# Gated linear recurrence plus short convolution block with RMS norms and projections

A Trainium2 kernel in Tile, and a series of changes to it. Each change is traced through the code, then its result is given.

Five token tiles are transposed on TensorE and split by ScalarE and VectorE into `xh` and `xl`, covering 560 token columns in 16 slices of 128 contraction rows. Each projection runs three matmuls per slice with weights streamed through the `raw`, `wh` and `wl` tags, which have four slots each. Eight heads alternate with eight convolution blocks of 128 channels, and the generator `attend` is resumed from `tick()` inside `projh`, so recurrence work falls between projection matmuls. The output projection then splits `mixf` in the same way, transposes the result back and adds the residual. Four PSUM pools of 3, 2, 1 and 2 one-bank tiles fill the eight banks; the start-up calls on `V`, `A`, `G` and `T` are issued through `_InOrder`, which keeps program order per engine, and after the names are reset data dependencies and slots order the work.

## The inputs

The reference program's inputs, by name, type and shape:

~~~text
x_prompt: float32 [1, 512, 2048]
x_sample: float32 [8, 4, 2048]
state_hgrn: float32 [1, 8, 8, 128, 128]
state_conv: float32 [1, 8, 2, 1024]
meta_tokens: float32 [16, 2048]
w_in: float32 [1, 2048, 8192]
conv_w: float32 [1, 3, 1024]
lb_param: float32 [1, 1024]
hgrn_norm_w: float32 [1, 128]
w_out: float32 [1, 2048, 2048]
pre_norm_w: float32 [1, 2048]
post_norm_w: float32 [1, 2048]
~~~

## The kernel

This version passes the check below.

~~~python
from contextlib import ExitStack
import concourse.bass as bass
import concourse.tile as tile
from concourse import mybir
from concourse.masks import make_identity
from concourse._compat import with_exitstack
F32 = mybir.dt.float32
F32R = mybir.dt.float32r
I32 = mybir.dt.int32
U8 = mybir.dt.uint8
AF = mybir.ActivationFunctionType
ALU = mybir.AluOpType
PSUM = bass.MemoryType.PSUM
P = 128
D = 2048
KT = D // P
SEQ = 512
NM = 16
NB = 8
TS = 4
NS = NB * TS
H = 8
LS = NM
L0 = NM + NS
TOK = NM + NS + SEQ
NOUT = NS + SEQ
HALF = L0 + SEQ // 2
W = SEQ // 2
MS = SEQ
EPS = 1e-6
FLOOR = 1e-30
KC = 8
LEVELS = (1, 2, 4, 8, 16, 32, 64)
KI = (0, 2, 1, 3)
QI = (2, 0, 3, 1)
EARLY = 7
class _InOrder:
    def __init__(self, tc, eng):
        self.tc, self.eng = tc, eng
    def __getattr__(self, name):
        op = getattr(self.eng, name)
        return lambda *a, **k: self.tc.keep_in_program_order(op(*a, **k))
@with_exitstack
def hymba_kernel(
    ctx: ExitStack,
    tc: tile.TileContext,
    x_prompt, x_sample, state_hgrn, state_conv, meta_tokens, w_in, conv_w, lb_param,
    hgrn_norm_w, w_out, pre_norm_w, post_norm_w, masks, bmask,
    y_prompt, y_sample, ns_hgrn_p, ns_conv_p, ns_hgrn_s, ns_conv_s,
):
    nc = tc.nc
    V, A, G, T = (_InOrder(tc, e) for e in (nc.vector, nc.scalar, nc.gpsimd, nc.tensor))
    const = ctx.enter_context(tc.tile_pool(name="const", bufs=1))
    wpool = ctx.enter_context(tc.tile_pool(name="wpool", bufs=1))
    mixp = ctx.enter_context(tc.tile_pool(name="mixp", bufs=1))
    ps_mm = ctx.enter_context(tc.tile_pool(name="ps_mm", bufs=3, space=PSUM))
    ps_lv = ctx.enter_context(tc.tile_pool(name="ps_lv", bufs=2, space=PSUM))
    ps_o = ctx.enter_context(tc.tile_pool(name="ps_o", bufs=1, space=PSUM))
    ps_tr = ctx.enter_context(tc.tile_pool(name="ps_tr", bufs=2, space=PSUM))
    xin = ExitStack()
    xpool = xin.enter_context(tc.tile_pool(name="xpool", bufs=1, side="right"))
    xh = xpool.tile([P, KT, TOK], F32R, name="xh")
    xl = xpool.tile([P, KT, TOK], F32R, name="xl")
    mixf = mixp.tile([P, KT, NOUT], F32, name="mixf")
    flat = mixf.rearrange("p e t -> p (e t)")
    pre = ExitStack()
    xr = pre.enter_context(tc.tile_pool(name="xr", bufs=1))
    XT = [(0, 96), (96, 200), (200, HALF), (HALF, HALF + P), (HALF + P, TOK)]
    xraw = [xr.tile([b - a, D], F32, name=f"xraw{i}") for i, (a, b) in enumerate(XT)]
    def load_x(i):
        a, b = XT[i]
        if i == 0:
            nc.sync.dma_start(xraw[0][L0:b], x_prompt[0, 0:b - L0])
            nc.sync.dma_start(wpr, pre_norm_w[0].rearrange("(r c) -> r c", c=P))
            nc.sync.dma_start(xraw[0][0:NM], meta_tokens)
            nc.sync.dma_start(xraw[0][LS:L0], x_sample.rearrange("b t d -> (b t) d"))
        else:
            nc.sync.dma_start(xraw[i], x_prompt[0, a - L0:b - L0])
    wts = {}
    raws = {}
    w2d = w_in[0]
    cols = [g * 1024 + i * P for i in range(H) for g in (1, 0, 2, 3, 5, 6, 4, 7)]
    nld = npr = 0
    def load_to(n):
        nonlocal nld
        while nld < min(n, len(cols) + KT):
            i = nld
            nld += 1
            src, c0 = (w2d, cols[i]) if i < len(cols) else (w_out[0], (i - len(cols)) * P)
            raws[i] = []
            for kc in range(KT // KC):
                raw = wpool.tile([P, KC, P], F32, name=f"raw_{i}_{kc}", tag="raw", bufs=4)
                nc.sync.dma_start(
                    raw,
                    src[kc * KC * P:(kc + 1) * KC * P, c0:c0 + P].rearrange("(k p) e -> p k e", p=P),
                )
                raws[i].append(raw)
    def prep_chunk(i, kc, sub):
        raw = raws[i][kc]
        wh = wpool.tile([P, KC, P], F32R, name=f"wh_{i}_{kc}", tag="wh", bufs=4)
        wl = wpool.tile([P, KC, P], F32R, name=f"wl_{i}_{kc}", tag="wl", bufs=4)
        A.copy(wh, raw)
        sub.tensor_tensor(wl, raw, wh.bitcast(F32), op=ALU.subtract)
        wts.setdefault(i, []).append((wh, wl))
    def prep_to(n):
        nonlocal npr
        load_to(n)
        while npr < min(n, len(cols) + KT):
            for kc in range(KT // KC):
                prep_chunk(npr, kc, V)
            raws.pop(npr)
            npr += 1
    ident = const.tile([P, P], F32, name="ident")
    make_identity(nc, ident)
    epst = const.tile([P, 1], F32, name="epst")
    V.memset(epst, EPS)
    mask = const.tile([P, 8, W], U8, name="mask")
    bm = const.tile([3 * NS, NB], F32, name="bm")
    cst = const.tile([P, 8, 18], F32, name="cst")
    lbp = xr.tile([8, P], F32, name="lbp")
    wpr = xr.tile([16, P], F32, name="wpr")
    rest = const.tile([32, P], F32, name="rest")
    V.memset(rest, 0.0)
    load_x(0)
    load_x(1)
    load_x(2)
    load_to(1)
    load_to(2)
    load_x(3)
    load_x(4)
    nc.sync.dma_start(lbp, lb_param[0].rearrange("(r c) -> r c", c=P))
    nc.sync.dma_start(rest[0:24], conv_w[0].rearrange("j (r c) -> (j r) c", c=P))
    nc.sync.dma_start(rest[24:25], hgrn_norm_w)
    scr = flat[0:NB * 2, 3 * D:3 * D + 1024]
    nc.sync.dma_start(scr, state_conv[0].rearrange("b j c -> (b j) c"))
    maskf = flat[:, 2 * D:2 * D + 1024].rearrange("p (l c) -> p l c", c=P)
    nc.sync.dma_start(maskf, masks)
    nc.sync.dma_start(bm, bmask)
    par = const.tile([P, P], F32, name="par")
    wpre = par[:, 0:16]
    lb = par[:, 32:40]
    oml = par[:, 40:48]
    hnw = par[:, 88:89]
    A.activation(par[:, 127:128], epst, AF.Sqrt)
    warm = ps_mm.tile([P, SEQ], F32, name="warm", tag="mm")
    for _ in range(8):
        T.matmul(warm[:, 0:P], ident, ident, start=True, stop=True)
    pt = ps_o.tile([P, SEQ], F32, name="pt_pre", tag="o")
    def cw(j, c):
        return par[:, 64 + j * 8 + c:64 + j * 8 + c + 1]
    def rsq(s, ss, n, p, scale):
        z = const.tile([P, 4], F32, name="rsq_z", tag="rsq_z", bufs=3)[:p, 0:n]
        u = const.tile([P, 4], F32, name="rsq_u", tag="rsq_u", bufs=3)[:p, 0:n]
        A.activation(s, ss, AF.Sqrt, bias=epst[0:p], scale=scale)
        V.tensor_scalar(z, ss, -0.5 * scale, -0.5 * EPS, op0=ALU.mult, op1=ALU.add)
        V.reciprocal(s, s)
        V.tensor_tensor(u, s, s, op=ALU.mult)
        V.tensor_tensor(u, u, z, op=ALU.mult)
        V.scalar_tensor_tensor(s, u, 1.5, s, op0=ALU.add, op1=ALU.mult)
    ssp = const.tile([P, 2, 5], F32, name="ssp")
    rst = const.tile([P, 5], F32, name="rst")
    ones = xpool.tile([P, P], F32, name="ones")
    rB = xpool.tile([P, TOK], F32, name="rB")
    r2B = xpool.tile([P, TOK], F32, name="r2B")
    V.memset(ones, 1.0)
    V.memset(ssp, 1.0)
    junk, junk2 = flat[:, 0:D // 2], flat[:, D:D + D // 2]
    def norm_x(i):
        n = XT[i][1] - XT[i][0]
        x = xraw[i]
        A.activation(junk[:n], x[:, 0:D // 2], AF.Square, accum_out=ssp[:n, 0, i:i + 1])
        V.scalar_tensor_tensor(junk2[:n], x[:, D // 2:D], 1.0, x[:, D // 2:D], op0=ALU.mult,
                               op1=ALU.mult, accum_out=ssp[:n, 1, i:i + 1])
    def scales(tiles):
        c0, c1 = XT[tiles[0]][0], XT[tiles[-1]][1]
        n = max(XT[i][1] - XT[i][0] for i in tiles)
        sl = slice(tiles[0], tiles[-1] + 1)
        ss, r = ssp[:n, 0, sl], rst[:n, sl]
        V.tensor_tensor(ss, ss, ssp[:n, 1, sl], op=ALU.add)
        rsq(r, ss, len(tiles), n, 1.0 / D)
        dgs = []
        for i in tiles:
            n = XT[i][1] - XT[i][0]
            dg = xr.tile([n, n], F32, name=f"dg{i}")
            V.tensor_scalar(dg, ident[0:n, 0:n], rst[:n, i:i + 1], None, op0=ALU.mult)
            dgs.append(dg)
        pr = ps_o.tile([P, SEQ], F32, name=f"pr{tiles[0]}", tag="o")
        def spread_():
            for i, dg in zip(tiles, dgs):
                a, b = XT[i]
                T.matmul(pr[:, a - c0:b - c0], ones[0:b - a], dg, start=True, stop=True)
            A.activation(rB[:, c0:c1], pr[:, 0:c1 - c0], AF.Copy)
            A.activation(r2B[:, c0:c1], pr[:, 0:c1 - c0], AF.Square)
        return spread_
    def turn_x(tiles, k):
        c0, c1 = XT[tiles[0]][0], XT[tiles[-1]][1]
        pool, tag = ((ps_tr, "tr"), (ps_lv, "lv"))[k % 2]
        pt = pool.tile([P, SEQ], F32, name=f"xt{tiles[0]}_{k}", tag=tag)[:, 0:c1 - c0]
        for i in tiles:
            a, b = XT[i]
            T.transpose(pt[:, a - c0:b - c0], xraw[i][:, k * P:(k + 1) * P], ident[0:b - a, 0:b - a])
        A.activation(xh[:, k, c0:c1], pt, AF.Identity, scale=wpre[:, k:k + 1])
        V.scalar_tensor_tensor(xl[:, k, c0:c1], pt, wpre[:, k:k + 1], xh[:, k, c0:c1].bitcast(F32),
                               op0=ALU.mult, op1=ALU.subtract)
    side = {"gen": None, "every": 0, "n": 0}
    def start(gen, every):
        side.update(gen=gen, every=every, n=0)
    def tick():
        side["n"] += 1
        if side["gen"] is not None and side["n"] % side["every"] == 0:
            if next(side["gen"], 0) == 0:
                side["gen"] = None
    def mmtile(n, lo, hf):
        c0, c1 = ((lo, HALF), (HALF, TOK))[hf]
        return ps_mm.tile([P, SEQ], F32, name=f"mm{n}_{hf}", tag="mm")[:, 0:c1 - c0], c0, c1
    def mmk(n, out, k):
        o, c0, c1 = out
        wh, wl = (t[:, k % KC, :] for t in wts[n][k // KC])
        T.matmul(o, wh, xh[:, k, c0:c1], start=(k == 0), stop=False)
        T.matmul(o, wh, xl[:, k, c0:c1], start=False, stop=False)
        T.matmul(o, wl, xh[:, k, c0:c1], start=False, stop=(k == KT - 1))
    def projh(n, lo, hf):
        out = mmtile(n, lo, hf)
        for k in range(KT):
            mmk(n, out, k)
            tick()
        if hf:
            wts.pop(n)
        return out[0]
    def pieces(hf, o, lo, q_order=False):
        e, od = (W, 0) if q_order else (0, W)
        base = HALF if hf else lo
        def part(c, n, off, rev):
            return o[:, c - base:c - base + n], rB[:, c:c + n], off, rev
        if hf == 0:
            return part(lo, L0 - lo, MS, 0), part(L0, P, e, 0), part(L0 + P, P, od, 1)
        return part(HALF, P, e + P, 0), part(HALF + P, P, od + P, 1)
    def dst(t, off, n, rev):
        r = t[:, off:off + n]
        return r[:, ::-1] if rev else r
    T.transpose(pt[:, 0:16], wpr, ident[0:16, 0:16])
    V.tensor_copy(wpre, pt[:, 0:16])
    norm_x(0)
    for k in range(KT):
        turn_x((0, 1), k)
        if k == 10:
            prep_chunk(0, 0, G)
        if k == 14:
            prep_chunk(0, 1, G)
    f0 = mmtile(0, 0, 0)
    for k in range(4):
        turn_x((2,), k)
    for k in range(KT):
        mmk(0, f0, k)
        if k + 4 < KT:
            turn_x((2,), k + 4)
    prep_chunk(1, 0, V)
    norm_x(1)
    prep_chunk(1, 1, G)
    norm_x(2)
    npr = 2
    q0 = mmtile(1, LS, 0)
    for k in range(8):
        mmk(1, q0, k)
    spread_ = scales((0, 1, 2))
    for k in range(8, KT):
        if k == 9:
            spread_()
        if k >= 10:
            turn_x((3, 4), k - 10)
        mmk(1, q0, k)
    f1 = mmtile(0, 0, 1)
    for k in range(KT):
        mmk(0, f1, k)
        if k + 6 < KT:
            turn_x((3, 4), k + 6)
    norm_x(3)
    norm_x(4)
    scales((3, 4))()
    V, A, G, T = nc.vector, nc.scalar, nc.gpsimd, nc.tensor
    T.transpose(pt[:, 32:40], lbp, ident[0:8, 0:8])
    V.tensor_copy(lb, pt[:, 32:40])
    lbm = const.tile([P, 8], F32, name="lbm")
    lbe = const.tile([P, 8], F32, name="lbe")
    V.tensor_tensor(lbm, lb, lb, op=ALU.max)
    V.tensor_tensor(lbm, lb, lbm, op=ALU.subtract)
    A.activation(lbe, lbm, AF.Sigmoid)
    A.activation(lbm, lbm, AF.Sigmoid, scale=-1.0)
    V.reciprocal(lbm, lbm)
    V.tensor_tensor(lbe, lbe, lbm, op=ALU.mult)
    V.reciprocal(lbm, lbe)
    V.tensor_tensor(lbe, lbe, lbm, op=ALU.mult)
    V.tensor_tensor(lb, lbe, lbe, op=ALU.subtract)
    V.tensor_scalar(oml, lb, -1.0, 1.0, op0=ALU.mult, op1=ALU.add)
    V.tensor_copy(mask[:, :, 0:P], maskf)
    V.tensor_copy(mask[:, :, P:W], maskf)
    cbuf = const.tile([P, 8, 16], F32, name="cbuf")
    def small_rest():
        pt = ps_o.tile([P, SEQ], F32, name="pt_rest", tag="o")
        T.transpose(pt[:, 0:32], rest, ident[0:32, 0:32])
        V.tensor_copy(par[:, 64:96], pt[:, 0:32])
        for c in range(8):
            T.transpose(pt[:, 128 + c * 16:144 + c * 16], scr[:, c * P:(c + 1) * P], ident[0:16, 0:16])
        V.tensor_copy(cbuf.rearrange("p c r -> p (c r)"), pt[:, 128:256])
    first = {(0, 0): f0[0], (1, 0): q0[0], (0, 1): f1[0]}
    pre.close()
    convp = xin.enter_context(tc.tile_pool(name="convp", bufs=1, side="right"))
    att = ExitStack()
    work = att.enter_context(tc.tile_pool(name="work", bufs=1))
    a_t = work.tile([P, 2 * W + P], F32, name="a_t")
    as_t = work.tile([NS, NS], F32, name="as_t")
    q_m = work.tile([P, NB * 36], F32, name="q_m")
    ssq = work.tile([P, 5], F32, name="ssq")
    for t in (a_t, as_t, q_m):
        G.memset(t, 0.0)
    G.memset(ssq, 1.0)
    def tl(name, n, bufs=1, p=P, dt=F32, pool=None):
        return (pool or work).tile([p, n], dt, name=name, tag=name, bufs=bufs)
    def pairs(t, m):
        return (t[:, 0:2 * (m + W)].rearrange("p (two s) -> p two s", two=2)[:, :, 0:W]
                .rearrange("p two (n q) -> p n two q", q=2 * m)[:, :, :, 0:m])
    def halves(t, m):
        return t.rearrange("p (n two m) -> p n two m", two=2, m=m)
    def spread(t, n, m):
        return t.rearrange("p two (n o) -> p n two o", o=1).to_broadcast([P, n, 2, m])
    def head(h, n0):
        f = tl("f", 640)
        kb = tl("kb", 640)
        prep_to(n0 + 2)
        for hf in range(2):
            o = first[n0, hf] if (n0, hf) in first else projh(n0, 0, hf)
            for src, r, off, rev in pieces(hf, o, 0):
                V.tensor_tensor(dst(f, off, src.shape[-1], rev), src, r, op=ALU.mult)
        fu, ku = f[:, 0:TOK], kb[:, 0:TOK]
        A.activation(ku, fu, AF.Sigmoid, scale=-1.0)
        A.activation(fu, fu, AF.Sigmoid)
        V.tensor_scalar(fu, fu, oml[:, h:h + 1], lb[:, h:h + 1], op0=ALU.mult, op1=ALU.add)
        V.tensor_scalar(fu, fu, FLOOR, None, op0=ALU.max)
        V.tensor_scalar(ku, ku, oml[:, h:h + 1], None, op0=ALU.mult)
        prep_to(n0 + 3)
        q = tl("q", 640)
        for hf in range(2):
            o = first[n0 + 1, hf] if (n0 + 1, hf) in first else projh(n0 + 1, LS, hf)
            for src, r, off, rev in pieces(hf, o, LS, True):
                V.tensor_tensor(dst(q, off, src.shape[-1], rev), src, r, op=ALU.mult)
        prep_to(n0 + 4)
        if h == 0:
            small_rest()
        vt = tl("vt", 624)
        for hf in range(2):
            o = projh(n0 + 2, 0, hf)
            for src, r, off, rev in pieces(hf, o, 0):
                V.tensor_tensor(dst(vt, off, src.shape[-1], rev), src, r, op=ALU.mult)
        A.copy(
            vt[:, MS + L0:624].rearrange("p (r t) -> p r t", r=2),
            vt[:, MS + NM:MS + L0].rearrange("p (o t) -> p o t", o=1).to_broadcast([P, 2, NS]),
        )
        g = tl("g", NOUT)
        start(attend(h, f, kb, q, vt, g), 6 if h == H - 1 else 8)
        prep_to(n0 + 5)
        for hf in range(2):
            o = projh(n0 + 3, LS, hf)
            c = slice(0, HALF - LS) if hf == 0 else slice(HALF - LS, NOUT)
            zs = tl("zs", HALF - LS, bufs=2, pool=convp)[:, 0:o.shape[-1]]
            V.tensor_tensor(g[:, c], o, rB[:, c.start + LS:c.stop + LS], op=ALU.mult)
            A.activation(zs, g[:, c], AF.Sigmoid)
            V.tensor_tensor(g[:, c], g[:, c], zs, op=ALU.mult)
    def attend(h, f, kb, q, vt, g):
        s0 = work.tile([P, NB, P], F32, name="s0", tag="s0", bufs=1)
        nc.gpsimd.dma_start(s0, state_hgrn[0, :, h].rearrange("b k v -> k b v"))
        vps = ps_tr.tile([P, SEQ], F32, name="vps", tag="tr")
        for j in range(4):
            T.transpose(vps[:, j * P:(j + 1) * P], vt[:, j * P:(j + 1) * P], ident)
        v = tl("v", SEQ)
        A.copy(v, vps)
        yield
        vps2 = ps_tr.tile([P, SEQ], F32, name="vps2", tag="tr")
        T.transpose(vps2[0:NM, 0:P], vt[:, MS:MS + NM], ident)
        T.transpose(vps2[0:3 * NS, P:2 * P], vt[:, MS + NM:624], ident)
        vm = tl("vm", P, p=NM)
        vs = tl("vs", P, p=NS)
        vh = tl("vh", P, p=3 * NS, dt=F32R)
        A.copy(vm, vps2[0:NM, 0:P])
        A.copy(vs, vps2[0:NS, P:2 * P])
        A.copy(vh, vps2[0:3 * NS, P:2 * P])
        V.tensor_tensor(vh[NS:2 * NS], vps2[NS:2 * NS, P:2 * P], vh[NS:2 * NS].bitcast(F32),
                        op=ALU.subtract)
        vbd = tl("vbd", NB * P, p=3 * NS, dt=F32R)
        V.tensor_tensor(
            vbd.rearrange("p (b v) -> p b v", b=NB),
            vh.bitcast(F32).rearrange("p (o v) -> p o v", o=1).to_broadcast([3 * NS, NB, P]),
            bm.rearrange("p (b o) -> p b o", o=1).to_broadcast([3 * NS, NB, P]), op=ALU.mult,
        )
        def level_s(li, m):
            pss = ps_tr.tile([P, SEQ], F32, name="lvs", tag="tr")[0:NS, 0:NS]
            T.matmul(pss, kb[:, MS + NM:MS + L0], q[:, MS:MS + NS], start=True, stop=True)
            mk = mask[0:NS, li, 0:NS]
            if m:
                V.copy_predicated(halves(as_t, m)[:, :, 1, :], halves(mk, m)[:, :, 1, :],
                                  halves(pss, m)[:, :, 1, :])
            else:
                V.copy_predicated(as_t, mk, pss)
        yield
        ps = ps_lv.tile([P, SEQ], F32, name="lv0", tag="lv")
        for r in range(4):
            kr = (r + 2) % 4
            T.matmul(ps[:, r * P:(r + 1) * P], kb[:, kr * P:(kr + 1) * P], q[:, r * P:(r + 1) * P],
                     start=True, stop=True)
        V.copy_predicated(
            a_t[:, 0:SEQ].rearrange("p (r c) -> p r c", c=P),
            mask[:, 0, 0:P].rearrange("p (o c) -> p o c", o=1).to_broadcast([P, 4, P]),
            ps.rearrange("p (r c) -> p r c", c=P),
        )
        level_s(0, 0)
        V.tensor_tensor(
            q[:, 0:SEQ].rearrange("p (h c) -> p h c", h=2), q[:, 0:SEQ].rearrange("p (h c) -> p h c", h=2),
            f[:, 0:SEQ].rearrange("p (h c) -> p h c", h=2)[:, ::-1, :], op=ALU.mult,
        )
        V.tensor_tensor(q[:, MS:MS + NS], q[:, MS:MS + NS], f[:, MS + NM:MS + L0], op=ALU.mult)
        kbs = tl("kbs", 3 * NS)
        p4 = None
        pm = f
        for li, m in enumerate(LEVELS):
            n = W // (2 * m)
            kc = tl("kc", W, bufs=2)
            A.copy(halves(kc, m), pairs(kb, m))
            yield
            ps = ps_lv.tile([P, SEQ], F32, name="lv", tag="lv")
            for j in range(2):
                T.matmul(ps[:, j * P:(j + 1) * P], kc[:, j * P:(j + 1) * P],
                         pairs(q, m)[:, j * n // 2:(j + 1) * n // 2], start=True, stop=True)
            V.copy_predicated(pairs(a_t, m), halves(mask[:, li + 1, :], m), halves(ps[:, 0:W], m))
            if m <= 2:
                level_s(li + 1, m)
            w = W // m
            pk = pm[:, 1:1 + 2 * (w - 1)].rearrange("p (two s) -> p two s", two=2)[:, :, ::2]
            pq = pm[:, 0:2 * (w + 1)].rearrange("p (two s) -> p two s", two=2)[:, ::-1, 0:w:2]
            V.tensor_tensor(pairs(kb, m), pairs(kb, m), spread(pk, n, m), op=ALU.mult)
            V.tensor_tensor(pairs(q, m), pairs(q, m), spread(pq, n, m), op=ALU.mult)
            if m <= 8:
                e = MS + (L0 if m <= 2 else NM)
                kv = halves(kb[:, MS:e], m)[:, :, 0, :]
                pv = pm[:, MS // m:e // m].rearrange("p (n two) -> p n two", two=2)
                V.tensor_tensor(kv, kv, pv[:, :, 1:2].to_broadcast([P, (e - MS) // (2 * m), m]), op=ALU.mult)
            if m <= 2:
                qv = halves(q[:, MS:MS + NS], m)[:, :, 1, :]
                pv = pm[:, (MS + NM) // m:(MS + L0) // m].rearrange("p (n two) -> p n two", two=2)
                V.tensor_tensor(qv, qv, pv[:, :, 0:1].to_broadcast([P, NS // (2 * m), m]), op=ALU.mult)
            end = {1: TOK, 2: TOK, 4: MS + NM}.get(m, MS)
            pn = tl(f"p{2 * m}", end // (2 * m) + 2)
            V.tensor_tensor(pn[:, 0:end // (2 * m)], pm[:, 0:end // m:2], pm[:, 1:end // m:2], op=ALU.mult)
            if 2 * m == TS:
                V.tensor_copy(
                    kbs.rearrange("p (r t) -> p r t", r=3),
                    kb[:, MS + NM:MS + L0].rearrange("p (o t) -> p o t", o=1).to_broadcast([P, 3, NS]),
                )
                V.tensor_copy(
                    q_m.rearrange("p (b s) -> p b s", s=36)[:, :, 0:TS],
                    q[:, MS:MS + NS].rearrange("p (b t) -> p b t", t=TS),
                )
                p4 = pn[:, (MS + NM) // TS:(MS + L0) // TS]
            pm = pn
        p128 = pm
        yield
        kps = ps_tr.tile([P, SEQ], F32, name="kps", tag="tr")
        for j in range(4):
            T.transpose(kps[:, j * P:(j + 1) * P], kb[:, j * P:(j + 1) * P], ident)
        kt = work.tile([P, 624], F32, name="kt", tag="vt")[:, 0:SEQ]
        A.copy(kt, kps)
        kps2 = ps_tr.tile([P, SEQ], F32, name="kps2", tag="tr")
        T.transpose(kps2[0:NM, 0:P], kb[:, MS:MS + NM], ident)
        T.transpose(kps2[0:3 * NS, P:2 * P], kbs, ident)
        ktm = tl("ktm", P, p=NM)
        kh = tl("kh", P, p=3 * NS, dt=F32R)
        A.copy(ktm, kps2[0:NM, 0:P])
        A.copy(kh, kps2[0:3 * NS, P:2 * P])
        V.tensor_tensor(kh[2 * NS:3 * NS], kps2[2 * NS:3 * NS, P:2 * P],
                        kh[2 * NS:3 * NS].bitcast(F32), op=ALU.subtract)
        st = work.tile([P, 5, P], F32, name="st", tag="st", bufs=1)
        yield
        dm = ps_tr.tile([P, SEQ], F32, name="dm", tag="tr")
        T.matmul(dm[:, 0:P], ktm, vm, start=True, stop=True)
        V.tensor_copy(st[:, 0, :], dm[:, 0:P])
        ds = ps_tr.tile([P, SEQ], F32, name="ds", tag="tr")
        for j in range(4):
            c = slice(j * P, (j + 1) * P)
            T.matmul(ds[:, c], kt[:, c], v[:, c], start=True, stop=True)
        for j in range(4):
            i = KI[j]
            V.scalar_tensor_tensor(st[:, j + 1, :], st[:, j, :], p128[:, i:i + 1],
                                   ds[:, i * P:(i + 1) * P], op0=ALU.mult, op1=ALU.add)
        nc.gpsimd.dma_start(ns_hgrn_p[0, 0, h], st[:, 4, :])
        yield
        po = ps_o.tile([P, SEQ], F32, name="po", tag="o")
        for j in range(4):
            c = slice(j * P, (j + 1) * P)
            cq = slice(QI[j] * P, (QI[j] + 1) * P)
            T.matmul(po[:, c], a_t[:, cq], v[:, KI[j] * P:(KI[j] + 1) * P], start=True, stop=False)
            T.matmul(po[:, c], q[:, cq], st[:, j, :], start=False, stop=True)
        sq = tl("f", 640)
        A.activation(sq[:, 0:SEQ], po, AF.Square)
        yield
        pso = ps_tr.tile([P, SEQ], F32, name="pso", tag="tr")
        po_s = pso[0:NS, 0:P]
        T.matmul(po_s, as_t, vs, start=True, stop=False)
        for b in range(NB):
            T.matmul(po_s, q_m[:, b * NS:(b + 1) * NS], s0[:, b, :], start=False, stop=(b == NB - 1))
        A.activation(sq[0:NS, SEQ:640], po_s, AF.Square)
        V.tensor_reduce(ssq[:, 0:4], sq[:, 0:SEQ].rearrange("p (j v) -> p j v", v=P),
                        axis=mybir.AxisListType.X, op=ALU.add)
        V.tensor_reduce(ssq[0:NS, 4:5], sq[0:NS, SEQ:640], axis=mybir.AxisListType.X, op=ALU.add)
        z, u, r = tl("rz", 5), tl("ru", 5), tl("rr", 5)
        V.tensor_scalar(z, ssq, 1.0 / P, EPS, op0=ALU.mult, op1=ALU.add)
        V.tensor_scalar(u.bitcast(I32), z.bitcast(I32), 1, None, op0=ALU.logical_shift_right)
        V.tensor_scalar(r.bitcast(I32), u.bitcast(I32), -1.0, float(0x5F3759DF), op0=ALU.mult, op1=ALU.add)
        for _ in range(3):
            V.tensor_tensor(u, r, r, op=ALU.mult)
            V.scalar_tensor_tensor(u, u, -0.5, z, op0=ALU.mult, op1=ALU.mult)
            V.scalar_tensor_tensor(r, u, 1.5, r, op0=ALU.add, op1=ALU.mult)
        V.tensor_tensor(
            sq[:, 0:SEQ].rearrange("p (j v) -> p j v", v=P), po.rearrange("p (j v) -> p j v", v=P),
            r[:, 0:4].rearrange("p (j o) -> p j o", o=1).to_broadcast([P, 4, P]), op=ALU.mult,
        )
        V.tensor_scalar(sq[0:NS, SEQ:640], po_s, r[0:NS, 4:5], None, op0=ALU.mult)
        V.tensor_tensor(s0, s0, p4.rearrange("p (b o) -> p b o", o=1).to_broadcast([P, NB, P]),
                        op=ALU.mult)
        for i in range(2):
            yield
            dss = ps_tr.tile([P, SEQ], F32, name="dss", tag="tr")
            T.matmul(dss, kh, vbd[:, i * SEQ:(i + 1) * SEQ], start=True, stop=True)
            V.tensor_tensor(s0[:, 4 * i:4 * i + 4, :], s0[:, 4 * i:4 * i + 4, :],
                            dss.rearrange("p (b v) -> p b v", v=P), op=ALU.add)
        nc.gpsimd.dma_start(ns_hgrn_s[0, :, h].rearrange("b k v -> k b v"), s0)
        yield
        yield
        mps = ps_tr.tile([P, SEQ], F32, name="mps", tag="tr")
        for j in range(4):
            T.transpose(mps[:, j * P:(j + 1) * P], sq[:, j * P:(j + 1) * P], ident)
        def quad(t):
            return t.rearrange("p (j two c) -> p j two c", two=2, c=P)
        for two in range(2):
            src = quad(mps)[:, :, two, ::-1] if two else quad(mps)[:, :, two, :]
            V.scalar_tensor_tensor(quad(mixf[:, h, NS:NOUT])[:, :, two, :], src, hnw,
                                   quad(g[:, NS:NOUT])[:, :, two, :], op0=ALU.mult, op1=ALU.mult)
        yield
        mps2 = ps_tr.tile([P, SEQ], F32, name="mps2", tag="tr")
        T.transpose(mps2[:, 0:NS], sq[0:NS, SEQ:640], ident[0:NS, 0:NS])
        V.scalar_tensor_tensor(mixf[:, h, 0:NS], mps2[:, 0:NS], hnw, g[:, 0:NS],
                               op0=ALU.mult, op1=ALU.mult)
    def conv(c, n0):
        lo = NM - 2
        prep_to(n0 + 2)
        cs = tl("cs", TOK - lo, pool=convp)
        for hf in range(2):
            o = projh(n0, lo, hf)
            c0 = hf * (HALF - lo)
            c1 = c0 + o.shape[-1]
            V.tensor_tensor(cs[:, c0:c1], o, r2B[:, c0 + lo:c1 + lo], op=ALU.mult)
        prep_to(n0 + 3)
        u = tl("u", SEQ + 2, pool=convp)
        us = convp.tile([P, NB, 6], F32, name="us", tag="us", bufs=1)
        V.tensor_copy(us[:, :, 0:2], cbuf[:, c, :].rearrange("p (b j) -> p b j", j=2))
        for hf in range(2):
            o = projh(n0 + 1, lo, hf)
            if hf == 0:
                V.tensor_tensor(u[:, 0:2], o[:, 0:2], cs[:, 0:2], op=ALU.mult)
                V.tensor_tensor(
                    us[:, :, 2:6], o[:, 2:2 + NS].rearrange("p (b t) -> p b t", t=TS),
                    cs[:, 2:2 + NS].rearrange("p (b t) -> p b t", t=TS), op=ALU.mult,
                )
                V.tensor_tensor(u[:, 2:2 + W], o[:, 2 + NS:], cs[:, 2 + NS:HALF - lo], op=ALU.mult)
            else:
                V.tensor_tensor(u[:, 2 + W:], o, cs[:, HALF - lo:], op=ALU.mult)
        y = tl("y", NOUT, pool=convp)
        yp = y[:, NS:NOUT]
        ysm = y[:, 0:NS].rearrange("p (b t) -> p b t", t=TS)
        for j in range(3):
            src = u[:, j:j + SEQ]
            ssrc = us[:, :, j:j + TS]
            if j == 0:
                V.tensor_scalar(yp, src, cw(j, c), None, op0=ALU.mult)
                V.tensor_scalar(ysm, ssrc, cw(j, c), None, op0=ALU.mult)
            else:
                V.scalar_tensor_tensor(yp, src, cw(j, c), yp, op0=ALU.mult, op1=ALU.add)
                V.scalar_tensor_tensor(ysm, ssrc, cw(j, c), ysm, op0=ALU.mult, op1=ALU.add)
        V.tensor_copy(cst[:, c, 0:2], u[:, SEQ:SEQ + 2])
        V.tensor_copy(cst[:, c, 2:18].rearrange("p (b j) -> p b j", j=2), us[:, :, 4:6])
        sls = (slice(0, HALF - LS), slice(HALF - LS, NOUT))
        V.tensor_tensor(y, y, rB[:, LS:TOK], op=ALU.mult)
        prep_to(n0 + 4)
        for hf in range(2):
            o = projh(n0 + 2, LS, hf)
            V.tensor_tensor(y[:, sls[hf]], o, y[:, sls[hf]], op=ALU.mult)
        prep_to(n0 + 5)
        gz = convp.tile([P, TOK - lo], F32, name="gz", tag="cs")
        for hf in range(2):
            o = projh(n0 + 3, LS, hf)
            zs = tl("zs", HALF - LS, bufs=2, pool=convp)[:, 0:o.shape[-1]]
            V.tensor_tensor(gz[:, sls[hf]], o, rB[:, sls[hf].start + LS:sls[hf].stop + LS], op=ALU.mult)
            A.activation(zs, gz[:, sls[hf]], AF.Sigmoid)
            V.tensor_tensor(gz[:, sls[hf]], gz[:, sls[hf]], zs, op=ALU.mult)
            V.tensor_tensor(mixf[:, 8 + c, sls[hf]], y[:, sls[hf]], gz[:, sls[hf]], op=ALU.mult)
    for i in range(H):
        head(i, 8 * i)
        conv(i, 8 * i + 4)
        assert side["gen"] is None
    att.close()
    opa = ctx.enter_context(tc.tile_pool(name="opa", bufs=1))
    mh = [opa.tile([P, NOUT], F32R, name=f"mh{e}") for e in range(EARLY)]
    ml = [opa.tile([P, NOUT], F32R, name=f"ml{e}") for e in range(EARLY)]
    SA = NS + W
    osplit = ((0, SA), (SA, NOUT))
    def split(e, c0, c1):
        A.copy(mh[e][:, c0:c1], mixf[:, e, c0:c1])
        V.tensor_tensor(ml[e][:, c0:c1], mixf[:, e, c0:c1], mh[e][:, c0:c1].bitcast(F32), op=ALU.subtract)
    for e in range(EARLY):
        split(e, 0, NOUT)
    xin.close()
    op = ctx.enter_context(tc.tile_pool(name="op", bufs=1, side="right"))
    mh += [op.tile([P, NOUT], F32R, name=f"mh{e}") for e in range(EARLY, KT)]
    ml += [op.tile([P, NOUT], F32R, name=f"ml{e}") for e in range(EARLY, KT)]
    for c0, c1 in osplit:
        for e in range(EARLY, KT):
            split(e, c0, c1)
    cso = op.tile([18, SEQ], F32, name="cso", tag="wpo", bufs=2)
    cso2 = op.tile([18, SEQ], F32, name="cso2", tag="wpo", bufs=2)
    for i, t in enumerate((cso, cso2)):
        pc = ps_tr.tile([P, SEQ], F32, name="pc", tag="tr")
        for c in range(4):
            T.transpose(pc[0:18, c * P:(c + 1) * P], cst[:, 4 * i + c, :], ident)
        A.copy(t, pc[0:18, :])
        cc = slice(i * SEQ, (i + 1) * SEQ)
        nc.gpsimd.dma_start(ns_conv_p[0, 0, :, cc], t[0:2])
        nc.gpsimd.dma_start(ns_conv_s[0, :, :, cc].rearrange("b j c -> (b j) c"), t[2:18])
    yts = op.tile([NS, D], F32, name="yts")
    RT = [(0, NS, yts)] + [(NS + i * P, NS + (i + 1) * P, flat[:, i * D:(i + 1) * D]) for i in range(4)]
    HR = ((1, 2, 0), (3, 4))
    acc = op.tile([P, 5, 5], F32, name="acc")
    V.memset(acc, 0.0)
    xs_ = {}
    def load_res(i):
        a, b, _ = RT[i]
        t = op.tile([P, D], F32, name="xres", tag="xres", bufs=4)[0:b - a]
        src = x_sample.rearrange("b t d -> (b t) d") if i == 0 else x_prompt[0, a - NS:b - NS]
        nc.gpsimd.dma_start(t, src)
        xs_[i] = t
    n0 = len(cols)
    yTs = ([], [])
    wpos = {}
    later = []
    def outp(d, hf):
        c0, c1 = osplit[hf]
        ps = ps_mm.tile([P, SEQ], F32, name="omm", tag="mm")
        o = ps[:, 0:c1 - c0]
        for e in range(KT):
            wh, wl = (t[:, e % KC, :] for t in wts[n0 + d][e // KC])
            T.matmul(o, wh, mh[e][:, c0:c1], start=(e == 0), stop=False)
            T.matmul(o, wh, ml[e][:, c0:c1], start=False, stop=False)
            T.matmul(o, wl, mh[e][:, c0:c1], start=False, stop=(e == KT - 1))
            if later and e >= 2:
                fn, *args = later.pop(0)
                fn(*args)
        if hf:
            wts.pop(n0 + d)
        yT = op.tile([P, c1 - c0], F32, name=f"yT{hf}", tag=f"yT{hf}", bufs=4)
        A.copy(yT, o)
        yTs[hf].append((d, yT))
    def turn_y(hf, slot):
        c0 = osplit[hf][0]
        ds_ = [d for d, _ in yTs[hf]]
        nd = len(ds_) * P
        off = ds_[0] * P
        wp = wpos[off // SEQ][:, off % SEQ:off % SEQ + nd]
        for i in HR[hf]:
            a, b, yt = RT[i]
            n = b - a
            pool, tag = ((ps_tr, "tr"), (ps_lv, "lv"))[i % 2]
            pt = pool.tile([P, SEQ], F32, name="yps", tag=tag)[0:n, 0:nd]
            for k, (_, yT) in enumerate(yTs[hf]):
                T.transpose(pt[:, k * P:(k + 1) * P], yT[:, a - c0:b - c0], ident)
            ys = yt[:, off:off + nd]
            A.activation(ys, pt, AF.Square, accum_out=acc[0:n, i, slot:slot + 1])
            V.tensor_tensor(ys, pt, wp[0:n], op=ALU.mult)
        yTs[hf].clear()
    def finish(hf):
        rows = HR[hf]
        if hf == 0:
            load_res(0)
        nr = len(rows)
        ss = op.tile([P, 3], F32, name="oss", tag="oss", bufs=2)[:, 0:nr]
        rs = op.tile([P, 3], F32, name="ors", tag="ors", bufs=2)[:, 0:nr]
        lo = min(rows)
        V.tensor_reduce(ss, acc[:, lo:lo + nr, :], axis=mybir.AxisListType.X, op=ALU.add)
        rsq(rs, ss, nr, P, 1.0 / D)
        for i in rows:
            a, b, yt = RT[i]
            n = b - a
            out = y_sample.rearrange("b t d -> (b t) d") if i == 0 else y_prompt[0, a - NS:b - NS]
            r = rs[0:n, i - lo:i - lo + 1]
            if hf == 0:
                V.scalar_tensor_tensor(yt, yt, r, xs_[i], op0=ALU.mult, op1=ALU.add)
                nc.sync.dma_start(out, yt)
                continue
            for c0, c1, e in ((0, 704, V), (1408, D, G), (704, 1408, V)):
                c = slice(c0, c1)
                if e is V:
                    V.scalar_tensor_tensor(yt[:, c], yt[:, c], r, xs_[i][:, c], op0=ALU.mult, op1=ALU.add)
                else:
                    A.activation(yt[:, c], yt[:, c], AF.Copy, scale=r)
                    G.tensor_tensor(yt[:, c], yt[:, c], xs_[i][:, c], op=ALU.add)
                (nc.sync if e is V else nc.scalar).dma_start(out[:, c], yt[:, c])
    def load_wpo(g):
        wpo = op.tile([P, SEQ], F32, name="wpo", tag="wpo", bufs=2)
        nc.gpsimd.dma_start(wpo, post_norm_w[:, g * SEQ:(g + 1) * SEQ].to_broadcast([P, SEQ]))
        wpos[g] = wpo
    for d in range(KT - 2):
        prep_to(n0 + d + 2)
        if d % 4 == 0:
            load_wpo(d // 4)
        for hf in range(2):
            outp(d, hf)
            if d % 4 == 3:
                later.append((turn_y, hf, d // 4))
    prep_to(n0 + KT)
    outp(KT - 2, 0)
    for i in (3, 4, 1, 2):
        load_res(i)
    outp(KT - 1, 0)
    later.append((turn_y, 0, 3))
    later.append((finish, 0))
    outp(KT - 2, 1)
    later.append((turn_y, 1, 3))
    outp(KT - 1, 1)
    turn_y(1, 4)
    finish(1)
_INS = ['x_prompt', 'x_sample', 'state_hgrn', 'state_conv', 'meta_tokens', 'w_in', 'conv_w',
        'lb_param', 'hgrn_norm_w', 'w_out', 'pre_norm_w', 'post_norm_w']
_OUTS = [((1, 512, 2048), 'float32'), ((8, 4, 2048), 'float32'), ((1, 1, 8, 128, 128), 'float32'),
         ((1, 1, 2, 1024), 'float32'), ((1, 8, 8, 128, 128), 'float32'), ((1, 8, 2, 1024), 'float32')]
def _constants():
    import numpy as np
    t = np.arange(P)
    m = np.zeros((P, 8, P), np.float32)
    m[:, 0] = np.eye(P, dtype=np.float32)
    for i, w in enumerate(LEVELS):
        ok = (t[:, None] // (2 * w) == t[None, :] // (2 * w)) & (t[:, None] // w != t[None, :] // w)
        m[:, i + 1] = ok
    b = (np.arange(3 * NS)[:, None] % NS // TS == np.arange(NB)[None, :]).astype(np.float32)
    return m, b
def kernel(**inputs):
    import numpy as _np
    import concourse.bacc as _bacc
    import concourse.tile as _tile
    from concourse import mybir as _mybir
    from concourse.bass_utils import run_bass_kernel_spmd as _run
    nc = _bacc.Bacc("TRN2", target_bir_lowering=False, num_devices=1)
    arrays, args = {}, []
    given = [(n, _np.ascontiguousarray(inputs[n])) for n in _INS]
    given += list(zip(("masks", "bmask"), _constants()))
    for name, a in given:
        arrays[f"in_{name}_dram"] = a
        args.append(nc.dram_tensor(f"in_{name}_dram", a.shape, _mybir.dt.from_np(a.dtype), kind="ExternalInput").ap())
    for i, (shape, dtype) in enumerate(_OUTS):
        dt = _mybir.dt.from_np(_np.dtype(dtype))
        args.append(nc.dram_tensor(f"out_{i}_dram", shape, dt, kind="ExternalOutput").ap())
    with _tile.TileContext(nc) as tc:
        hymba_kernel(tc, *args)
    r = _run(nc, [arrays], core_ids=[0])
    return tuple(r.results[0][f"out_{i}_dram"] for i in range(len(_OUTS)))
~~~

## The check

Each version is built for the chip and then run in the instruction-level simulator with its race detector on. The run must end, and the outputs must be finite and agree with the reference within bounds. A version can fail by a data race (a PSUM bank conflict among them), a semaphore race, a deadlock, NaN or inf, wrong values, a read of memory that it has not written, or a refusal by the build. The simulator fills memory that was never written with NaN and refuses most reads of bytes that still belong to an earlier tile. Tile gives a tile its slot at its first write; tiles of one tag take their slots in the order in which the code first writes them, while other ready work may be reordered; a deadlock over slots is found when the kernel is built.

## Change 1, to the kernel above

~~~diff
--- before.py
+++ after.py
@@ -143,8 +143,10 @@
     hnw = par[:, 88:89]
     A.activation(par[:, 127:128], epst, AF.Sqrt)
     warm = ps_mm.tile([P, SEQ], F32, name="warm", tag="mm")
-    for _ in range(8):
-        T.matmul(warm[:, 0:P], ident, ident, start=True, stop=True)
+    def keep_busy(n):
+        for _ in range(n):
+            T.matmul(warm[:, 0:P], ident, ident, start=True, stop=True)
+    keep_busy(8)
     pt = ps_o.tile([P, SEQ], F32, name="pt_pre", tag="o")
     def cw(j, c):
         return par[:, 64 + j * 8 + c:64 + j * 8 + c + 1]
@@ -241,43 +243,47 @@
     T.transpose(pt[:, 0:16], wpr, ident[0:16, 0:16])
     V.tensor_copy(wpre, pt[:, 0:16])
     norm_x(0)
-    for k in range(KT):
+    KA = 7
+    for k in range(KA):
         turn_x((0, 1), k)
-        if k == 10:
-            prep_chunk(0, 0, G)
-        if k == 14:
+        keep_busy(0)
+    for k in range(KA):
+        turn_x((2,), k)
+    prep_chunk(0, 0, V)
+    f0 = mmtile(0, 0, 0)
+    mm_done = 0
+    for k in range(KA, KT):
+        turn_x((0, 1, 2), k)
+        if k == 9:
             prep_chunk(0, 1, G)
-    f0 = mmtile(0, 0, 0)
-    for k in range(4):
-        turn_x((2,), k)
-    for k in range(KT):
-        mmk(0, f0, k)
-        if k + 4 < KT:
-            turn_x((2,), k + 4)
-    prep_chunk(1, 0, V)
+        if k == 13:
+            prep_chunk(1, 0, G)
+        if k >= KA + 3:
+            mmk(0, f0, mm_done)
+            mm_done += 1
+    prep_chunk(1, 1, V)
     norm_x(1)
-    prep_chunk(1, 1, G)
     norm_x(2)
     npr = 2
+    for k in range(mm_done, KT):
+        mmk(0, f0, k)
     q0 = mmtile(1, LS, 0)
-    for k in range(8):
-        mmk(1, q0, k)
     spread_ = scales((0, 1, 2))
-    for k in range(8, KT):
-        if k == 9:
+    for k in range(KT):
+        if k == 11:
             spread_()
-        if k >= 10:
-            turn_x((3, 4), k - 10)
+        if k >= 9:
+            turn_x((3, 4), k - 9)
         mmk(1, q0, k)
     f1 = mmtile(0, 0, 1)
     for k in range(KT):
         mmk(0, f1, k)
-        if k + 6 < KT:
-            turn_x((3, 4), k + 6)
+        if k + 7 < KT:
+            turn_x((3, 4), k + 7)
     norm_x(3)
     norm_x(4)
     scales((3, 4))()
-    V, A, G, T = nc.vector, nc.scalar, nc.gpsimd, nc.tensor
+    pt = ps_tr.tile([P, SEQ], F32, name="pt_lb", tag="tr")
     T.transpose(pt[:, 32:40], lbp, ident[0:8, 0:8])
     V.tensor_copy(lb, pt[:, 32:40])
     lbm = const.tile([P, 8], F32, name="lbm")
@@ -292,6 +298,7 @@
     V.tensor_tensor(lbe, lbe, lbm, op=ALU.mult)
     V.tensor_tensor(lb, lbe, lbe, op=ALU.subtract)
     V.tensor_scalar(oml, lb, -1.0, 1.0, op0=ALU.mult, op1=ALU.add)
+    V, A, G, T = nc.vector, nc.scalar, nc.gpsimd, nc.tensor
     V.tensor_copy(mask[:, :, 0:P], maskf)
     V.tensor_copy(mask[:, :, P:W], maskf)
     cbuf = const.tile([P, 8, 16], F32, name="cbuf")
~~~

It wraps the warm-up matmuls in `keep_busy`, regroups the `turn_x`, `prep_chunk` and `mmk` calls, gives the `lbp` transpose a `ps_tr` tile `pt_lb`, and resets the engine names after `oml`. Two things are to be checked: whether every slice of `xh` and `xl` is written before `mmk` reads it, and whether each single-slot `ps_o` tile is released before the next one's first write in the kept order.

The first two loops call `turn_x((0, 1), k)` and `turn_x((2,), k)` for k = 0 to 6, and `turn_x((0, 1, 2), k)` covers 7 to 15. Columns 0 to 303 of all 16 slices of `xh` and `xl` are thus written. `mmk(0, f0, mm_done)` starts at k = 10 and reads slices 0 to 5; slices 6 to 15 are read after the loop. Columns 304 to 559 come from `turn_x((3, 4), k - 9)` for slices 0 to 6 and `turn_x((3, 4), k + 7)` for 7 to 15, the latter seven trips before `mmk(0, f1, k)` reads them. Every read follows its write.

Tag `o` has one slot. `pt_pre` is touched only by the `wpr` transpose and the copy to `wpre`, both ahead of the loops, because `lbp` goes to `pt_lb`. `pr0` is written at `if k == 11:`, and its two readers, into `rB` and `r2B`, stand in `spread_` ahead of `pr3`. `pt_lb` takes a `tr` slot whose readers are written earlier. Each last access precedes the next first write.

Verdict: it passes the check.

Result: the version passed the check.

## Change 2, to the kernel above

~~~diff
--- before.py
+++ after.py
@@ -272,8 +272,8 @@
     f1 = mmtile(0, 0, 1)
     for k in range(KT):
         mmk(0, f1, k)
-        if k + 6 < KT:
-            turn_x((3, 4), k + 6)
+        if k + 7 < KT:
+            turn_x((3, 4), k + 7)
     norm_x(3)
     norm_x(4)
     scales((3, 4))()
~~~

It changes the offset at which the `f1` loop calls `turn_x((3, 4), ...)` from `k + 6` to `k + 7`, together with its bound. Two things are to be checked: whether the two loops that call `turn_x((3, 4), ...)` together write every `k` of `xh` and `xl`, and whether the `tr` and `lv` slots that `turn_x` takes by parity are released in time.

The `q0` loop calls `turn_x((3, 4), k - 10)` for k = 10 to 15, which writes slices 0 to 5 in columns 304 to 559 of `xh` and `xl`. The `f1` loop calls `turn_x((3, 4), k + 7)` for k = 0 to 8, which writes slices 7 to 15. That is 6 + 9 = 15 slices of 16; the calls with `(0, 1)` and `(2,)` stop at column 304, so nobody writes slice 6 there. `mmk(0, f1, k)` at k = 6 issues `T.matmul(o, wh, xh[:, k, c0:c1], start=(k == 0), stop=False)` with c0 = 304 and c1 = 560, and reads bytes of `xh` that were never written.

The slot parity now runs from 5 straight to 7, both tag `lv`. Its two slots hold slices 3 and 5; slice 7 takes that of slice 3, whose two readers stand earlier in the kept order. The slots are released in time.

A chip would be harmed too: 128 of the 2048 contraction rows would be stale SBUF bytes in `f1` and in every later second-half projection.

Verdict: it reads memory that it has not written, or goes out of bounds.

Result: the version read memory that it had not written, or went out of bounds.

~~~text
RuntimeError: Attempt to read data for sbuf tensor xh_79 (id: 6) accessed memory that's uninitialized
~~~

## Change 3, on top of change 1

~~~diff
--- before.py
+++ after.py
@@ -246,7 +246,7 @@
     KA = 7
     for k in range(KA):
         turn_x((0, 1), k)
-        keep_busy(0)
+        keep_busy(1)
     for k in range(KA):
         turn_x((2,), k)
     prep_chunk(0, 0, V)
@@ -283,7 +283,6 @@
     norm_x(3)
     norm_x(4)
     scales((3, 4))()
-    pt = ps_tr.tile([P, SEQ], F32, name="pt_lb", tag="tr")
     T.transpose(pt[:, 32:40], lbp, ident[0:8, 0:8])
     V.tensor_copy(lb, pt[:, 32:40])
     lbm = const.tile([P, 8], F32, name="lbm")
~~~

It issues one warm-up matmul after each of the first `turn_x((0, 1), k)` calls and removes the `pt_lb` tile, so the `lbp` transpose writes `pt_pre` again. Two things are to be checked: whether `warm` gives back its `mm` slot before `f0`, `q0` and `f1` need all three, and whether `pt_pre` can be released before `pr0` is first written in the kept program order.

`warm` is written by `keep_busy(8)` and then once after each of seven turns, 15 matmuls in all, and nothing reads it. `T` keeps program order, so the last of them precedes `mmk(0, f0, mm_done)`. Tag `mm` has three slots for `warm`, `f0` and `q0`; `f1` takes the one that `warm` has given back. This place holds.

Tag `o` has one slot, taken by `pt_pre` at `T.transpose(pt[:, 0:16], wpr, ident[0:16, 0:16])`. With `pt_lb` gone, `T.transpose(pt[:, 32:40], lbp, ident[0:8, 0:8])` writes `pt_pre` too, so the slot returns only after it and `V.tensor_copy(lb, pt[:, 32:40])`. `pr0` needs that slot at `if k == 11:`. The reset of `T` stands below `oml`, so the `lbp` transpose is kept behind the `pr0` matmul. The matmul waits for the slot, the slot for the transpose, the transpose for the matmul.

The rest of `q0` and the `f1` matmuls are stuck behind it, so the four `wh` slots of weights 0 and 1 stay held and `raw` fills.

Verdict: it deadlocks.

Result: the version deadlocked.

~~~text
DeadlockException: Deadlock detected!
Tile pr0_358 (needed by I-402, InstMatmult from kernel.py::42) is waiting for a slot of tag 'o' of pool 'ps_o' (bufs=1); all of that tag's slots are held by pt_pre_137.
Tile wh_2_0_611 (needed by I-613, InstTensorCopy from kernel.py::102) is waiting for a slot of tag 'wh' of pool 'wpool' (bufs=4); all of that tag's slots are held by wh_0_0_219, wh_0_1_242, wh_1_0_279, wh_1_1_304.
Tile raw_4_0_804 (needed by I-805, InstDMACopy from kernel.py::93) is waiting for a slot of tag 'raw' of pool 'wpool' (bufs=4); all of that tag's slots are held by raw_2_0_607, raw_2_1_609, raw_3_0_674, raw_3_1_676.
If the tiles on a line above must be live at the same time, raise bufs= for their tag or give some of them another tag.
  line 772, in kernel: with _tile.TileContext(nc) as tc:
~~~

## Change 4, to the kernel above

~~~diff
--- before.py
+++ after.py
@@ -143,8 +143,10 @@
     hnw = par[:, 88:89]
     A.activation(par[:, 127:128], epst, AF.Sqrt)
     warm = ps_mm.tile([P, SEQ], F32, name="warm", tag="mm")
-    for _ in range(8):
-        T.matmul(warm[:, 0:P], ident, ident, start=True, stop=True)
+    def keep_busy(n):
+        for _ in range(n):
+            T.matmul(warm[:, 0:P], ident, ident, start=True, stop=True)
+    keep_busy(8)
     pt = ps_o.tile([P, SEQ], F32, name="pt_pre", tag="o")
     def cw(j, c):
         return par[:, 64 + j * 8 + c:64 + j * 8 + c + 1]
@@ -277,7 +279,6 @@
     norm_x(3)
     norm_x(4)
     scales((3, 4))()
-    V, A, G, T = nc.vector, nc.scalar, nc.gpsimd, nc.tensor
     T.transpose(pt[:, 32:40], lbp, ident[0:8, 0:8])
     V.tensor_copy(lb, pt[:, 32:40])
     lbm = const.tile([P, 8], F32, name="lbm")
~~~

It wraps the warm-up matmuls in `keep_busy` and removes the line that resets `V`, `A`, `G` and `T`, so all later calls through them keep program order. Two things are to be checked: whether `pt_pre`, which the `lbp` transpose writes, can free its `ps_o` slot for `pr0` and `pr3`, and whether the interleaved `attend` and `projh` work can run in written order.

`keep_busy(8)` issues the same eight matmuls, and `pt` still names `pt_pre` at `T.transpose(pt[:, 32:40], lbp, ident[0:8, 0:8])`. Tag `o` has one slot. `pt_pre` takes it at the `wpr` transpose and gives it back only when all its accesses are done, the `lbp` transpose and `V.tensor_copy(lb, pt[:, 32:40])` included. `pr0` needs the slot at `if k == 9:` in the `q0` loop, earlier in the code. With the reset line removed, `T` is still the `_InOrder` wrapper at the `lbp` transpose, which therefore stays behind the `pr0` matmuls. The first `pr0` matmul waits for the slot, the slot waits for the transpose, and the transpose waits for that matmul: one slot, one holder, no free one.

`attend` runs only from `tick()`, so its calls have a fixed place between `mmk` calls, and that written order is workable. It stands behind the circle, however. `A.copy(wh, raw)` for weight 2 is kept behind the `rB` activation, which needs `pr0`; weights 2 and 3 then fill the four `raw` slots and the next load waits.

Verdict: it deadlocks.

Result: the version deadlocked.

~~~text
DeadlockException: Deadlock detected!
Tile pr0_402 (needed by I-406, InstMatmult from kernel.py::42) is waiting for a slot of tag 'o' of pool 'ps_o' (bufs=1); all of that tag's slots are held by pt_pre_137.
Tile raw_4_0_824 (needed by I-825, InstDMACopy from kernel.py::93) is waiting for a slot of tag 'raw' of pool 'wpool' (bufs=4); all of that tag's slots are held by raw_2_0_627, raw_2_1_629, raw_3_0_694, raw_3_1_696.
If the tiles on a line above must be live at the same time, raise bufs= for their tag or give some of them another tag.
  line 767, in kernel: with _tile.TileContext(nc) as tc:
~~~

## Change 5, on top of change 1

~~~diff
--- before.py
+++ after.py
@@ -298,7 +298,6 @@
     V.tensor_tensor(lbe, lbe, lbm, op=ALU.mult)
     V.tensor_tensor(lb, lbe, lbe, op=ALU.subtract)
     V.tensor_scalar(oml, lb, -1.0, 1.0, op0=ALU.mult, op1=ALU.add)
-    V, A, G, T = nc.vector, nc.scalar, nc.gpsimd, nc.tensor
     V.tensor_copy(mask[:, :, 0:P], maskf)
     V.tensor_copy(mask[:, :, P:W], maskf)
     cbuf = const.tile([P, 8, 16], F32, name="cbuf")
~~~

It removes the line that resets `V`, `A`, `G` and `T` after `oml`, so the rest of the kernel issues through the `_InOrder` wrappers. Two things are to be checked: whether tiles that share a tag in `head`, `attend` and `conv` can be released in the kept order, and whether the `later`, `yT`, `wpo` and `xres` uses in the output projection need no reordering.

After `start(...)` come 32 ticks in `head` and 128 in `conv`. `attend` has 18 yields and needs 19 resumptions; one per 8 ticks gives 20, one per 6 gives 26. Each head's generator therefore ends before the next `head`. Within it, `sq = tl("f", 640)` is written after the last read of `f` in the first trip of `LEVELS`, `kt` takes `vt` after all transposes of `vt`, and `po_s` is read before the first `dss`. In `conv`, `gz` takes `cs` after its last multiply. `prep_to(n0 + 3)` reuses the two `wh` slots of a projection already written out. Written order frees each slot before its next use.

`turn_y` for the first four `yT0` runs inside `outp(3, 1)`, and for the four `yT1` inside `outp(4, 0)`, each before the fifth tile of its tag. `wpo` group 2 loads at d = 8, after both uses of group 0. `load_res(0)` is the fifth `xres` tile on four slots, but it is an `nc.gpsimd.dma_start`, outside `G`. It waits alone until row 1 is added, and row 0 is read last in `HR[0]`.

Verdict: it passes the check.

Result: the version passed the check.

## Change 6, on top of change 1

~~~diff
--- before.py
+++ after.py
@@ -283,7 +283,7 @@
     norm_x(3)
     norm_x(4)
     scales((3, 4))()
-    pt = ps_tr.tile([P, SEQ], F32, name="pt_lb", tag="tr")
+    V, A, G, T = nc.vector, nc.scalar, nc.gpsimd, nc.tensor
     T.transpose(pt[:, 32:40], lbp, ident[0:8, 0:8])
     V.tensor_copy(lb, pt[:, 32:40])
     lbm = const.tile([P, 8], F32, name="lbm")
~~~

It removes the `pt_lb` tile, returning the `lbp` transpose to `pt_pre`, and resets `V`, `A`, `G` and `T` just before that transpose. Two things are to be checked: whether the `lbp` transpose and its copy can be scheduled early enough to free `pt_pre` for `pr0`, and whether the `lb` and `oml` chain is ordered by its data dependencies without the wrappers.

`pt` names `pt_pre` again at `T.transpose(pt[:, 32:40], lbp, ident[0:8, 0:8])`, so the single `o` slot returns only after that transpose and the copy to `lb`. `pr0` wants it at `if k == 11:`, earlier in the code. The reset now stands directly above the transpose, so `T` is `nc.tensor` and `V` is `nc.vector` there, and neither passes through `keep_in_program_order`. The transpose needs `lbp` from its DMA, `ident`, and the earlier `wpre` copy out of `pt_pre`; none of these needs `pr0`. The copy writes columns 32 to 39 of `par`, apart from `wpre` in 0 to 15. Both can be moved ahead while `pr0` waits, the slot comes back, and `pr0` and then `pr3` follow.

In the chain, `lbm` is computed from `lb`, `lbe` reads `lbm`, the second sigmoid overwrites `lbm` after that read, and `V.tensor_tensor(lb, lbe, lbe, op=ALU.subtract)` overwrites `lb` before `oml` reads it. Every link is a read after a write or a write after a read on the same tile, tracked from the accesses across VectorE and ScalarE. The wrappers are not needed for its order.

Verdict: it passes the check.

Result: the version passed the check.

## Change 7, to the kernel above

This one passes the check and is taken as given; a later change starts from it.

~~~diff
--- before.py
+++ after.py
@@ -143,8 +143,10 @@
     hnw = par[:, 88:89]
     A.activation(par[:, 127:128], epst, AF.Sqrt)
     warm = ps_mm.tile([P, SEQ], F32, name="warm", tag="mm")
-    for _ in range(8):
-        T.matmul(warm[:, 0:P], ident, ident, start=True, stop=True)
+    def keep_busy(n):
+        for _ in range(n):
+            T.matmul(warm[:, 0:P], ident, ident, start=True, stop=True)
+    keep_busy(8)
     pt = ps_o.tile([P, SEQ], F32, name="pt_pre", tag="o")
     def cw(j, c):
         return par[:, 64 + j * 8 + c:64 + j * 8 + c + 1]
~~~

## Change 8, on top of change 1

~~~diff
--- before.py
+++ after.py
@@ -246,7 +246,7 @@
     KA = 7
     for k in range(KA):
         turn_x((0, 1), k)
-        keep_busy(0)
+        keep_busy(1)
     for k in range(KA):
         turn_x((2,), k)
     prep_chunk(0, 0, V)
~~~

It changes `keep_busy(0)` to `keep_busy(1)`, adding one warm-up matmul into `warm` after each of the first seven `turn_x((0, 1), k)` calls. Two things are to be checked: whether `warm` still gives up its `mm` slot before `f0`, `q0` and `f1` hold all three, and whether the added matmuls leave the `tr` and `lv` tiles of `turn_x` undisturbed.

`warm` is written by eight matmuls from `keep_busy(8)` and seven more, one after each `turn_x((0, 1), k)` with k = 0 to 6. Nothing reads it, so its slot returns after the fifteenth matmul. `T` keeps program order here, and that matmul stands before the loop over `turn_x((2,), k)`, hence before the first write of `f0` at k = 10 of the third loop. Tag `mm` has three slots: `f0` and `q0` take two beside `warm`, and `f1`, the fourth tile of the tag, finds the slot of `warm` free.

Each `[P, SEQ]` F32 tile is 2 KiB per partition, one bank, and the pools of 3, 2, 1 and 2 tiles use all eight. The Trainium skill's PSUM page states that a starting matmul clears its own bank's written bits only, so `warm` disturbs no `tr` or `lv` tile. The added matmuls read only `ident` and write only `warm`; they wait on no `turn_x` result. Each transposed tile is still read by its activation and its `scalar_tensor_tensor` before a later tile of its tag takes the slot.

Verdict: it passes the check.

Result: the version passed the check.

## Change 9, on top of change 7

~~~diff
--- before.py
+++ after.py
@@ -274,12 +274,11 @@
     f1 = mmtile(0, 0, 1)
     for k in range(KT):
         mmk(0, f1, k)
-        if k + 6 < KT:
-            turn_x((3, 4), k + 6)
+        if k + 7 < KT:
+            turn_x((3, 4), k + 7)
     norm_x(3)
     norm_x(4)
     scales((3, 4))()
-    V, A, G, T = nc.vector, nc.scalar, nc.gpsimd, nc.tensor
     T.transpose(pt[:, 32:40], lbp, ident[0:8, 0:8])
     V.tensor_copy(lb, pt[:, 32:40])
     lbm = const.tile([P, 8], F32, name="lbm")
@@ -294,6 +293,7 @@
     V.tensor_tensor(lbe, lbe, lbm, op=ALU.mult)
     V.tensor_tensor(lb, lbe, lbe, op=ALU.subtract)
     V.tensor_scalar(oml, lb, -1.0, 1.0, op0=ALU.mult, op1=ALU.add)
+    V, A, G, T = nc.vector, nc.scalar, nc.gpsimd, nc.tensor
     V.tensor_copy(mask[:, :, 0:P], maskf)
     V.tensor_copy(mask[:, :, P:W], maskf)
     cbuf = const.tile([P, 8, 16], F32, name="cbuf")
~~~

It moves the `f1` loop's `turn_x((3, 4), ...)` offset from `k + 6` to `k + 7` and moves the engine-name reset after `oml`. Two things are to be checked: whether the calls of `turn_x((3, 4), ...)` together write every `k` of `xh` and `xl`, and whether `pt_pre` can be released before `pr0` is first written when the `lbp` transpose keeps program order.

The `q0` loop still calls `turn_x((3, 4), k - 10)`, which writes slices 0 to 5 in columns 304 to 559, and the `f1` loop now writes slices 7 to 15. Slice 6 is in neither range, so `mmk(0, f1, k)` at k = 6 would read unwritten bytes of `xh`. That fault shows only when the kernel runs; a circle over slots is found earlier, when it is built.

Tag `o` has one slot, and `pt_pre` takes it at the `wpr` transpose. Its last accesses are `T.transpose(pt[:, 32:40], lbp, ident[0:8, 0:8])` and `V.tensor_copy(lb, pt[:, 32:40])`. `pr0` needs the slot at `if k == 9:` in the `q0` loop. Because the reset now follows `oml`, the `lbp` transpose goes through the `_InOrder` wrapper and is kept behind the `pr0` matmuls. The first of these waits for the slot, the slot for the transpose, and the transpose for that matmul.

The rest of `q0` and all of `f1` stay behind, so weights 0 and 1 hold the four `wh` slots, weight 2 is never split, and the four `raw` slots fill.

Verdict: it deadlocks.

Result: the version deadlocked.

~~~text
DeadlockException: Deadlock detected!
Tile pr0_402 (needed by I-406, InstMatmult from kernel.py::42) is waiting for a slot of tag 'o' of pool 'ps_o' (bufs=1); all of that tag's slots are held by pt_pre_137.
Tile wh_2_0_626 (needed by I-628, InstTensorCopy from kernel.py::102) is waiting for a slot of tag 'wh' of pool 'wpool' (bufs=4); all of that tag's slots are held by wh_0_0_204, wh_0_1_228, wh_1_0_350, wh_1_1_356.
Tile raw_4_0_819 (needed by I-820, InstDMACopy from kernel.py::93) is waiting for a slot of tag 'raw' of pool 'wpool' (bufs=4); all of that tag's slots are held by raw_2_0_622, raw_2_1_624, raw_3_0_689, raw_3_1_691.
If the tiles on a line above must be live at the same time, raise bufs= for their tag or give some of them another tag.
  line 768, in kernel: with _tile.TileContext(nc) as tc:
~~~
